# A change to a kernel

A Trainium2 kernel in Tile. Each change is traced through the code before it is run; then its result is given, and at the end why.

## The inputs

From the reference program:

~~~python
D_MODEL = 1024
BATCH = 1
SEQ = 1024
DEPTH = 1
HEAD_DIM = 64
GRID_W = 64
NA_HEADS = 8
NA_KH_MAX = 8
NA_KW = 16
NA_QCB = NA_KW
NA_SPAN = 2 * NA_KW
SW_HEADS = 8
SW_KV_HEADS = 2
SW_WINDOW = 128
SW_BLOCK = 128
T5_BUCKETS = 32
T5_MAX_DIST = 128
FFN_HIDDEN = -(-8 * D_MODEL // (3 * 256)) * 256
A_W = NA_HEADS * HEAD_DIM
B_QW = SW_HEADS * HEAD_DIM
B_KVW = SW_KV_HEADS * HEAD_DIM
IN_WIDTHS = [A_W, A_W, A_W, B_QW, B_KVW, B_KVW, D_MODEL, D_MODEL]
IN_WIDTH = sum(IN_WIDTHS)
IN_SPLITS = list(np.cumsum(IN_WIDTHS)[:-1])
RMS_EPS = 1e-6
NEG_INF = -1e30
kernel_name = "hybrid_natten_swa_gated_encoder_block"
_drawn_inputs = setup_inputs
def setup_inputs(seed: int = 0) -> dict:
    key = jax.random.key(seed)
    ks = jax.random.split(key, 18)
    f32 = jnp.float32
    def w(k, shape, fan_in):
        return jax.random.normal(k, shape, f32) * fan_in ** -0.5
    def gain(k, shape):
        return 1.0 + 0.05 * jax.random.normal(k, shape, f32)
    return {
        "x": jax.random.normal(ks[0], (BATCH, SEQ, D_MODEL), f32),
        "norm_mix": gain(ks[1], (DEPTH, D_MODEL)),
        "w_in": w(ks[2], (DEPTH, D_MODEL, IN_WIDTH), D_MODEL),
        "q_norm_a": gain(ks[3], (DEPTH, HEAD_DIM)),
        "k_norm_a": gain(ks[4], (DEPTH, HEAD_DIM)),
        "rpb_a": 0.1 * jax.random.normal(ks[5], (DEPTH, 2 * NA_KH_MAX - 1, 2 * NA_KW - 1, NA_HEADS), f32),
        "q_norm_b": gain(ks[6], (DEPTH, HEAD_DIM)),
        "k_norm_b": gain(ks[7], (DEPTH, HEAD_DIM)),
        "sink_b": 1.0 + 0.5 * jax.random.normal(ks[8], (DEPTH, SW_HEADS), f32),
        "t5_table": 0.1 * jax.random.normal(ks[9], (T5_BUCKETS, SW_HEADS), f32),
        "w_branch_a": w(ks[10], (DEPTH, A_W, D_MODEL), A_W),
        "w_branch_b": w(ks[11], (DEPTH, B_QW, D_MODEL), B_QW),
        "w_out": w(ks[12], (DEPTH, D_MODEL, D_MODEL), D_MODEL),
        "norm_ffn": gain(ks[13], (DEPTH, D_MODEL)),
        "w_gate": w(ks[14], (DEPTH, D_MODEL, FFN_HIDDEN), D_MODEL),
        "w_up": w(ks[15], (DEPTH, D_MODEL, FFN_HIDDEN), D_MODEL),
        "w_down": w(ks[16], (DEPTH, FFN_HIDDEN, D_MODEL), FFN_HIDDEN),
    }
def setup_inputs(seed=0):
    import zlib
    import numpy as np
    out = dict(_drawn_inputs(seed))
    spreads = {}
    factors = {'norm_mix': 5.489,
     'q_norm_a': 8.0,
     'k_norm_a': 8.0,
     'rpb_a': 6.878,
     'q_norm_b': 8.0,
     'k_norm_b': 8.0,
     'sink_b': 8.0,
     't5_table': 8.0,
     'norm_ffn': 6.508}
    for name, (base, spread) in spreads.items():
        noise = np.random.default_rng([zlib.crc32(name.encode()), seed]).standard_normal(out[name].shape)
        drawn = base * np.exp(spread * noise) if base else spread * noise
        out[name] = __import__('jax').numpy.asarray(drawn.astype(out[name].dtype))
    for name, factor in factors.items():
        out[name] = (out[name] * factor).astype(out[name].dtype)
    return out
~~~

## The kernel

This version passes the check below. Parts that the changes do not touch are left out, as marked.

~~~python
from contextlib import ExitStack
import numpy as np
import concourse.bass as bass
import concourse.tile as tile
from concourse import mybir
from concourse.masks import make_identity
from concourse._compat import with_exitstack
F32 = mybir.dt.float32
F32R = mybir.dt.float32r
AF = mybir.ActivationFunctionType
ALU = mybir.AluOpType
AX = mybir.AxisListType
T = 1024
D = 1024
FFN = 2816
HD = 64
NEG = -1e30
EPS = 1e-6
@with_exitstack
def block_kernel(ctx, tc, x, xt, small, w_in, rpb, t5, w_ba, w_bb, w_out, w_gate, w_up, w_down,
                 onehot, swmask, namask, out):
    nc = tc.nc
    P = 128
    cst = ctx.enter_context(tc.tile_pool(name="cst", bufs=1))
    big = ctx.enter_context(tc.tile_pool(name="big", bufs=1))
    wp = ctx.enter_context(tc.tile_pool(name="wp", bufs=1))
    psp = ctx.enter_context(tc.tile_pool(name="psp", bufs=1, space=bass.MemoryType.PSUM))
    drp = ctx.enter_context(tc.tile_pool(name="drp", bufs=1, space=bass.MemoryType.DRAM))
    ctx.enter_context(tc.manual_schedule(engines={mybir.EngineType.PE}))
    BANKS = {"pj": 3, "s": 2, "t": 2, "o": 1}
    RING = ("pj", "pj", "s", "s", "t", "t", "pj", "o")
    def bank(tag, name):
        return psp.tile([P, 512], F32, tag=tag, name=name, bufs=BANKS[tag])
    def f(ap):
        return ap.bitcast(F32)
    def split(hi, lo, src, eng=None):
        nc.scalar.copy(hi, src)
        (eng or nc.vector).tensor_tensor(lo, src, f(hi), ALU.subtract)
    NWU = 8
    def w_hi(name):
        return wp.tile([P, 512], F32R, tag="whi", name=name + "h", bufs=NWU)
    def w_lo(name):
        return wp.tile([P, 512], F32R, tag="wlo", name=name + "l", bufs=NWU)
    def w_stage(name):
        return wp.tile([P, 1024], F32, tag="wst", name=name + "s", bufs=2)
    def slot_u(nm, dt=F32):
        return big.tile([P, T], dt, tag="U", name=nm, bufs=8)
    def slot_v(nm, dt=F32):
        return big.tile([P, T], dt, tag="V", name=nm, bufs=8)
    def feature_tiles(nm):
        return (big.tile([P, 8, T], F32R, tag="Lh", name=nm + "h", bufs=1),
                big.tile([P, 8, T], F32R, tag="Ll", name=nm + "l", bufs=1))
    def half_cols(h):
        return slice(h * 512, h * 512 + 512)
    def tok(t):
        return slice(t * P, (t + 1) * P)
    ident = cst.tile([P, P], F32, name="ident")
    make_identity(nc, ident)
    mhalf = cst.tile([P, 8], F32, name="mhalf")
    nc.gpsimd.memset(mhalf, -0.5)
    cols = cst.tile([P, 28], F32, name="cols")
    gmix = cols[:, 0:8]
    gq = {"a": cols[:, 8:9], "b": cols[:, 10:11]}
    gk = {"a": cols[:, 9:10], "b": cols[:, 11:12]}
    nsink = cols[:, 12:20]
    gffn = cols[:, 20:28]
    def rsqrt_mean(dst, ss, n, width):
        nc.gpsimd.tensor_scalar(dst, ss, 1.0 / n, EPS, op0=ALU.mult, op1=ALU.add)
        nc.gpsimd.tensor_tensor(dst, dst, mhalf[:, :width], ALU.pow)
    hTh, hTl = feature_tiles("hT")
    xts = [(slot_u if i < 4 else slot_v)(f"x{i}") for i in range(8)]
    def load_x(i):
        nc.sync.dma_start(xts[i], x[tok(i), :])
    def norm_x(i):
        ss = cst.tile([P, 2], F32, tag="ss", name=f"ssm{i}", bufs=2)
        rs = cst.tile([P, 1], F32, tag="rs", name=f"rsm{i}", bufs=2)
        junk = slot_u(f"junk{i}")
        if i == 0:
            a, b = half_cols(0), half_cols(1)
            nc.scalar.activation(junk[:, a], xts[i][:, a], AF.Square, accum_out=ss[:, 0:1])
            nc.vector.tensor_tensor_reduce(junk[:, b], xts[i][:, b], xts[i][:, b], 1.0, 0.0,
                                           ALU.mult, ALU.add, ss[:, 1:2])
            nc.gpsimd.tensor_tensor(rs, ss[:, 0:1], ss[:, 1:2], ALU.add)
            rsqrt_mean(rs, rs, D, 1)
        else:
            nc.scalar.activation(junk, xts[i], AF.Square, accum_out=ss[:, 0:1])
            rsqrt_mean(rs, ss[:, 0:1], D, 1)
        nc.vector.tensor_scalar_mul(xts[i], xts[i], rs)
    def put_features(k, c, tp):
        nc.scalar.activation(hTh[:, k, c], tp, AF.Copy, scale=gmix[:, k:k + 1])
        nc.vector.scalar_tensor_tensor(hTl[:, k, c], tp, gmix[:, k:k + 1], f(hTh[:, k, c]),
                                       op0=ALU.mult, op1=ALU.subtract)
    def load_small():
        nc.sync.dma_start(cols, small)
        nc.vector.tensor_scalar_mul(nsink, nsink, -1.0)
        for b in "ab":
            nc.vector.tensor_scalar_mul(gq[b], gq[b], HD ** -0.5)
    def features(p):
        tps = [bank("st"[b // 2], f"tp{p}_{b}") for b in range(4)]
        for j in range(2):
            for k in range(8):
                nc.tensor.transpose(tps[k % 4][:, tok(2 * (k // 4) + j)], xts[2 * p + j][:, tok(k)], ident)
        for k in range(8):
            put_features(k, slice(p * 256, p * 256 + 256), tps[k % 4][:, (k // 4) * 256:(k // 4) * 256 + 256])
    warm = cst.tile([P, 1], F32, name="warm")
    nc.scalar.activation(warm, mhalf[:, 0:1], AF.Exp)
    load_x(0)
    load_x(1)
    load_small()
    o_dram = drp.tile([8 * P, T], F32, name="o_dram")
    swe = drp.tile([8, 512], F32, name="swe")
    nae = drp.tile([64, 744], F32, name="nae")
    vnat = drp.tile([2 * T, HD], F32, name="vnat")
    order = [("na", 0), ("sw", 0), ("na", 1), ("sw", 1), ("na", 2), ("na", 3)]
    def group_columns(kind, idx):
        if kind == "na":
            return ((128 * idx, 128), (512 + 128 * idx, 128), (1024 + 128 * idx, 128)), 2, 2
        return ((1536 + 256 * idx, 256), (2048 + 64 * idx, 64), (2176 + 64 * idx, 64)), 4, 1
    class GroupWeights:
        def __init__(self, gi, spare=()):
            self.gi, self.spare = gi, spare
            self.ranges = group_columns(*order[gi])[0]
            self.st, self.his, self.los = [], [], []
        def load(self, u):
            st = (self.spare[u - 2] if self.spare and u > 1 else w_stage(f"wg{self.gi}_{u}"))[:, :768]
            st = st.rearrange("p (k c) -> p k c", k=2)
            c0 = 0
            for off, w in self.ranges:
                nc.sync.dma_start(st[:, :, c0:c0 + w],
                                  w_in[0, u * 256:(u + 1) * 256, off:off + w].rearrange("(k p) c -> p k c", p=P))
                c0 += w
            self.st.append(st)
        def split(self, k):
            hi, lo = w_hi(f"wg{self.gi}_{k}"), w_lo(f"wg{self.gi}_{k}")
            split(hi[:, :384], lo[:, :384], self.st[k // 2][:, k % 2, :], nc.gpsimd if k % 2 and self.gi > 1 else nc.vector)
            self.his.append(hi)
            self.los.append(lo)
        def all(self):
            for u in range(4):
                self.load(u)
                self.split(2 * u)
                self.split(2 * u + 1)
            return self
    groups = {}
    ready = set()
    att = {}
    def pop(pending):
        if pending:
            pending.pop(0)()
            if len(pending) == 1:
                pending.pop(0)()
    def projection(gi, weights, pending, after=None):
        kind, idx = order[gi]
        ap = att["pool"]
        b = "a" if kind == "na" else "b"
        _, nq, nk = group_columns(kind, idx)
        nh, nqk = nq + nk, (nq + nk) * HD
        his, los = weights.his, weights.los
# ... lines 159 to 161 left out
        k1 = [slot_v(f"k1{gi}_{j}", F32R) for j in range(nk)]
        k2 = [slot_v(f"k2{gi}_{j}", F32R) for j in range(nk)]
        groups[gi] = (q, k1, k2, v)
        qns, late_v = [], []
        def layout(s0):
            sw = kind == "sw"
            def spot(tp, rows, j):
                return tp[rows, :].rearrange("p (r s c) -> p s r c", s=4, r=16)[:, j] if sw else tp[rows, tok(j)]
            def rows16(z):
                return z.rearrange("p (r x) -> p r x", r=16) if sw else z
            def put(z, rows):
                if not sw:
                    return z[rows, s0 * P:(s0 + 4) * P]
                return z[rows, :].rearrange("p (r h x) -> p r h x", r=16, h=2)[:, :, s0 // 4, :]
            def put_both(z, own, oth, src, g):
                nc.scalar.activation(put(z, own), rows16(src), AF.Copy, scale=g)
                nc.vector.scalar_tensor_tensor(put(z, oth), rows16(src), g, f(put(z, own)),
                                               op0=ALU.mult, op1=ALU.subtract)
            def pair(p_):
                tq = bank("pj", f"tq{gi}_{s0}_{p_}")
                for j in range(4):
                    nc.tensor.transpose(spot(tq, slice(0, P), j), qns[s0 + j][:, tok(p_)], ident)
                for e in range(2):
                    own, oth = slice(e * HD, e * HD + HD), slice(HD - e * HD, 2 * HD - e * HD)
                    put_both(q[2 * p_ + e], own, oth, tq[own, :], gq[b][own, :])
            def keys():
                tk = bank("pj" if gi else "o", f"tk{gi}_{s0}")
                for j in range(4):
                    nc.tensor.transpose(spot(tk, slice(0, nk * HD), j), qns[s0 + j][:, nq * HD:nqk], ident)
                for e in range(nk):
                    own, oth = slice(e * HD, e * HD + HD), slice(HD - e * HD, 2 * HD - e * HD)
                    put_both(k1[e], own, oth, tk[own, :], gk[b][own, :])
                    for c in ([slice(0, T)] if s0 and kind == "sw" else
                              [slice(s0 * P, s0 * P + 512)] if kind == "na" else []):
                        nc.sync.dma_start(f(k2[e][oth, c]), f(k1[e][own, c]))
                        nc.sync.dma_start(f(k2[e][own, c]), f(k1[e][oth, c]))
            def done():
                if s0 == 4:
                    if late_v:
                        split(v[0][:, :, 0, :], v[0][:, :, 1, :], late_v.pop())
                    ready.add(gi)
            return [keys] + [lambda p_=p_: pair(p_) for p_ in range(nq // 2)] + [done]
        for t in range(8):
            ps = bank("pj", f"pj{gi}_{t}")
            for k in range(8):
                lh, ll = hTh[:, k, tok(t)], hTl[:, k, tok(t)]
                nc.tensor.matmul(ps[:, :384], lh, his[k][:, :384], start=(k == 0), stop=False)
                nc.tensor.matmul(ps[:, :384], lh, los[k][:, :384], start=False, stop=False)
                nc.tensor.matmul(ps[:, :384], ll, his[k][:, :384], start=False, stop=(k == 7))
                if (t % 4, k) in ((0, 6), (1, 3), (2, 1)):
                    pop(pending)
                if after and t == 6 and k in (3, 7):
                    after.load(k // 4)
                if after and t == 7 and k:
                    after.split(k - 1)
                    if k in (2, 4):
                        after.load(k // 2 + 1)
                yield 0.489
            ss = ap.tile([P, 8], F32, tag="ss", name=f"ss{gi}_{t}", bufs=2)
            qn = ap.tile([P, 320], F32, tag="qn", name=f"qn{gi}_{t}", bufs=5)
            nc.scalar.activation(qn[:, :nqk], ps[:, :nqk], AF.Square)
            nc.vector.tensor_reduce(ss[:, :nh], qn[:, :nqk].rearrange("p (h e) -> p h e", e=HD),
                                    axis=AX.X, op=ALU.add)
            rsqrt_mean(ss[:, :nh], ss[:, :nh], HD, nh)
            if kind == "na":
                for j in range(nk):
                    split(v[j][:, t, 0, :], v[j][:, t, 1, :], ps[:, nqk + j * HD:nqk + j * HD + HD])
            else:
                vs = ap.tile([P, HD], F32, tag="vs", name=f"vs{gi}_{t}", bufs=2)
                nc.scalar.copy(vs, ps[:, nqk:384])
                dst = vnat[idx * T + t * 8:idx * T + t * 8 + 1, :]
                nc.sync.dma_start(bass.AP(dst.tensor, dst.offset, [[64 * HD, 16], [HD, 8], [1, HD]]), vs)
                if t == 7:
                    vr = slot_v(f"vr{gi}")[:, :512].rearrange("p (b e) -> p b e", e=HD)
                    nc.sync.dma_start(vr, vnat[idx * T:(idx + 1) * T, :].rearrange("(b p) e -> p b e", p=P))
                    late_v.append(vr)
            nc.vector.tensor_mul(qn[:, :nqk].rearrange("p (h e) -> p h e", e=HD),
                                 ps[:, :nqk].rearrange("p (h e) -> p h e", e=HD),
                                 ss[:, :nh].unsqueeze(2).to_broadcast([P, nh, HD]))
            qns.append(qn)
            if after and t == 7:
                after.split(7)
            if t % 4 == 3:
                pending += layout(t - 3)
    def load_units(nm, src, n):
        st = w_stage(nm).rearrange("p (k c) -> p k c", c=P)
        nc.sync.dma_start(st[:, :n, :], src.rearrange("(k p) c -> p k c", p=P))
        blocks = []
        for u in range(n // 4):
            hi, lo = w_hi(f"{nm}_{u}"), w_lo(f"{nm}_{u}")
            split(hi, lo, st[:, 4 * u:4 * u + 4, :].rearrange("p k c -> p (k c)"))
            blocks += [(hi[:, tok(kk)], lo[:, tok(kk)]) for kk in range(4)]
        return blocks
    def product(ps, blocks, mh, ml, c):
        n = len(blocks)
        for k, (wh, wl) in enumerate(blocks):
            nc.tensor.matmul(ps, wh, mh[k][:, c], start=(k == 0), stop=False)
            nc.tensor.matmul(ps, wh, ml[k][:, c], start=False, stop=False)
            nc.tensor.matmul(ps, wl, mh[k][:, c], start=False, stop=(k == n - 1))
            yield 0.648
    def run(gen):
        for _ in gen:
            pass
    hTh_k, hTl_k = [hTh[:, k] for k in range(8)], [hTl[:, k] for k in range(8)]
    def gate_weights(br, d):
        off = (2304, 3328)[br] + d * P
        return load_units(f"wg{br}{d}", w_in[0, :, off:off + P], 8)
    early = {}
    o_rows = {}
    def load_o(r):
        o_rows[r] = slot_u(f"oTh{r}", F32R), slot_v(f"oTl{r}", F32R)
        st = w_stage(f"ol{r}")
        nc.sync.dma_start(st, o_dram[tok(r), :])
        split(*o_rows[r], st)
    def filler(pending):
        for gi in range(1, len(order)):
# ... lines 278 to 281 left out
        for d, br in ((0, 1), (1, 1), (0, 0)):
            wg_next = None
            for half in range(2):
# ... lines 285 to 287 left out
                for k, cost in enumerate(product(pg, wg, hTh_k, hTl_k, half_cols(half))):
                    if (half, k) in ((0, 6), (1, 3), (2, 1)):
                        pop(pending)
                    yield cost
                if br:
                    raw = wp.tile([P, 512], F32, tag=("whi", "wlo")[half], name=f"graw{d}_{half}", bufs=NWU)
                    (nc.vector.tensor_copy if half else nc.scalar.copy)(raw, pg)
                    early[d, br, half] = raw
            wg = wg_next
    pending = []
    w0_stage = [slot_u("wst2"), slot_u("wst3")]
    weights = {gi: GroupWeights(gi, w0_stage if gi == 0 else ()) for gi in range(len(order))}
    norm_x(0)
    norm_x(1)
    idle = bank("o", "idle")
    for i in range(26):
        nc.tensor.transpose(idle[:, tok(i % 4)], ident, ident)
    features(0)
    for u in range(2):
        weights[0].load(u)
    load_x(2)
    for u in range(2, 4):
        weights[0].load(u)
    for k in range(8):
        weights[0].split(k)
    for i in range(3, 8):
        load_x(i)
    with tc.tile_pool(name="at", bufs=1) as ap:
        att["pool"] = ap
        first = projection(0, weights[0], pending, weights[1])
        for i, _ in enumerate(first):
            if i in (7, 23, 39):
                norm_x((i + 9) // 8)
                norm_x((i + 17) // 8)
            if i in (13, 28, 44):
                features((i + 4) // 16)
            if i == 30:
                for h in range(8):
                    src = rpb[h:h + 1, :, :]
                    nc.sync.dma_start(nae[8 * h:8 * h + 8, :].rearrange("p (a b) -> p a b", b=24),
                                      bass.AP(src.tensor, src.offset, [[1, 8], [31, 31], [1, 24]]))
        anti = ap.tile([P, P], F32, name="anti")
        nc.gpsimd.memset(anti, 0.0)
        nc.gpsimd.affine_select(out=anti, in_=anti, compare_op=ALU.not_equal, fill=1.0,
                                base=-(P - 1), pattern=[[1, P]], channel_multiplier=1)
        def window_table():
            oh = ap.tile([P, 512], F32, tag="bias", name="oh", bufs=2)
            swm = ap.tile([P, 512], F32, tag="bias", name="swm", bufs=2)
            t5s = ap.tile([P, 8], F32, name="t5s")
            nc.scalar.dma_start(oh[:32, :], onehot)
            nc.scalar.dma_start(swm[:8, :], swmask)
            nc.scalar.dma_start(t5s[:32, :], t5)
            pe = bank("t", "pswe")
            nc.tensor.matmul(pe[:8, :], t5s[:32, :8], oh[:32, :], start=True, stop=True)
            nc.vector.tensor_add(swm[:8, :], pe[:8, :], swm[:8, :])
            nc.sync.dma_start(swe, swm[:8, :])
        window_table()
        def bias_table(kind, h):
            raw = ap.tile([P, 384], F32, tag="braw", name=f"br{kind}{h}", bufs=1)
            if kind == "na":
                src, steps = nae[8 * h:8 * h + 1, 0:384], [[24, 16], [744, 8], [1, 384]]
            else:
                src, steps = swe[h:h + 1, 0:384], [[1, P], [1, 384]]
            nc.sync.dma_start(raw, bass.AP(src.tensor, src.offset, steps))
            bt = ap.tile([P, 768], F32, tag="bias", name=f"b{kind}{h}", bufs=2)
            if kind == "na":
                nc.sync.dma_start(bt, namask)
            pb = bank("t", f"pb{kind}{h}")
            nc.tensor.matmul(pb[:, :384], anti, raw, start=True, stop=True)
            if kind == "sw":
                nc.vector.tensor_copy(bt[:, :384], pb[:, :384])
                return lambda qb: bt[:, 128:384] if qb == 0 else (bt[:, 0:256] if qb == 7 else bt[:, 0:384])
            v = pb[:, :384].rearrange("p (a d b) -> p d a b", a=16, d=3)
            for o in (0, 384):
                nc.vector.tensor_add(
                    bt[:, o:o + 384].rearrange("p (d a b) -> p d a b", d=3, a=16), v,
                    bt[:, o:o + 384].rearrange("p (d a b) -> p d a b", d=3, a=16))
            return lambda qb: bt[:, 512:768] if qb == 0 else (bt[:, 384:640] if qb == 7 else bt[:, 0:384])
        heads = []
        for gi, (kind, idx) in enumerate(order):
# ... lines 368 to 371 left out
        def scores(hd, qb):
# ... lines 373 to 381 left out
            E = ap.tile([P, 388], F32, tag="E", name="E" + nm_, bufs=5)
            nm = ap.tile([P, 2], F32, tag="nm", name="nm" + nm_, bufs=5)
            sw = hd["kind"] == "sw"
            sk = nsink[:, hd["h"]:hd["h"] + 1]
            nc.vector.tensor_tensor_reduce(E[:, :n], s[:, :n], hd["bias"](qb), -1.0, sk if sw else 1e30,
                                           ALU.add, ALU.min, nm[:, 0:1])
# ... lines 388 to 395 left out
        def flip(hd, kb):
# ... lines 397 to 399 left out
            tp = bank("t", "tp" + nm_)
            for j, qq in enumerate(range(q0, q1 + 1)):
                ko = (kb - max(0, qq - 1)) * P
                nc.tensor.transpose(tp[:, tok(j)], hd["E"][qq][:, ko:ko + P], ident)
            ph = ap.tile([P, 384], F32R, tag="ph", name="ph" + nm_, bufs=4)
            pl = ap.tile([P, 384], F32R, tag="pl", name="pl" + nm_, bufs=4)
            split(ph[:, :n], pl[:, :n], tp[:, :n])
            hd["P"][kb] = (ph, pl)
        def store_half(hd, half):
            gi, e = hd["gi"], hd["hl"] % 2
            pair = (gi, hd["hl"] // 2)
            if pair not in of_tiles:
                of_tiles[pair] = ap.tile([P, T], F32, tag="of", name=f"of{gi}_{hd['hl']}", bufs=1)
            of = of_tiles[pair]
            own, oth = slice(e * HD, e * HD + HD), slice(HD - e * HD, 2 * HD - e * HD)
            O = hd["O"][half]
            if hd["kind"] == "na":
                dst, sh = of[own, half_cols(half)], lambda z: z
            else:
                dst = of[own, :].rearrange("p (s r c) -> p r s c", r=16, s=8)[:, 8 * half:8 * half + 8]
                sh = lambda z: z.rearrange("p (r s c) -> p r s c", r=8, s=8)
            nc.scalar.copy(dst, sh(O[oth, :]))
            nc.vector.tensor_add(dst, sh(O[own, :]), dst)
            if e == 1 and half == 1:
                row = ((0 if hd["kind"] == "na" else 4) + hd["h"] // 2) * P
                nc.sync.dma_start(o_dram[row:row + P, :], of)
# ... lines 426 to 444 left out
        done_chunks = [0.0, 0]
        def fill(target):
            done_chunks[0] = max(done_chunks[0], target)
            while done_chunks[1] < done_chunks[0]:
                if next(fill_it, None) is None:
                    done_chunks[1] = 1 << 30
                done_chunks[1] += 1
        steps = [(hd, qb) for hd in heads for qb in range(8)]
        n = len(steps)
        blocks = [(hd, kb) for hd in heads for kb in range(8)]
        LT, LP = 3, 5
# ... lines 456 to 460 left out
        for gi, (kind, _) in enumerate(order):
# ... lines 462 to 487 left out
    ypool = yp.enter_context(tc.tile_pool(name="yp", bufs=1))
    yT = ypool.tile([P, 8, T], F32, name="yT")
    sgs = {}
    def load_branch(d, br):
        return load_units(f"wb{br}{d}", (w_ba, w_bb)[br][0, :, tok(d)], 4)
    def gate(d, br):
        done = (d, br, 0) in early
        wg = None if done else gate_weights(br, d)
        for half in range(2):
            if not done:
                pg = bank(("pj", "s")[1 - br], f"pg{d}_{br}_{half}")
                run(product(pg, wg, hTh_k, hTl_k, half_cols(half)))
            else:
                pg = early[d, br, half]
            sg = ypool.tile([P, 512], F32, tag="sg", name=f"sg{d}_{br}_{half}", bufs=3)
            nc.scalar.activation(sg, pg, AF.Sigmoid)
            sgs[d, br, half] = sg
    def branch(d, br, halves=(0, 1)):
        if (d, br) not in branch_weights:
            branch_weights[d, br] = load_branch(d, br)
        wbr = branch_weights[d, br]
        oh_, ol_ = ([o_rows[4 * br + j][z] for j in range(4)] for z in range(2))
        for half in halves:
            c = half_cols(half)
            pb = bank("s" if (d, br) == (1, 1) else ("t", "t", "o", "pj")[2 - 2 * br + half], f"pb{d}_{br}_{half}")
            run(product(pb, wbr, oh_, ol_, c))
            sg = sgs.pop((d, br, half))
            if br == 1:
                nc.vector.tensor_mul(yT[:, d, c], pb, sg)
            else:
                nc.vector.tensor_mul(sg, pb, sg)
                nc.gpsimd.tensor_add(yT[:, d, c], yT[:, d, c], sg)
# ... lines 520 to 530 left out
        for br in (1, 0):
# ... lines 532 to 536 left out
        for half in range(2) if d == 7 else ((0, 1),):
# ... lines 538 to 543 left out
    x1_dram = drp.tile([D, T], F32, name="x1_dram")
    u_dram = drp.tile([77 * P, 512], F32, name="u_dram")
    x1 = [slot_v(f"x1_{m}") for m in range(8)]
    for m in range(8):
        nc.scalar.dma_start(x1[m], xt[tok(m), :])
    yh_k, yl_k = [yh[:, k] for k in range(8)], [yl[:, k] for k in range(8)]
    hp = ctx.enter_context(tc.tile_pool(name="hp", bufs=1))
    ones = hp.tile([P, P], F32, name="ones")
    nc.gpsimd.memset(ones, 1.0)
    rsb = [hp.tile([P, 512], F32, name=f"rsb{h}") for h in range(2)]
    LO, HI = half_cols(0), half_cols(1)
    sums = []
    def scratch(nm):
        return hp.tile([P, 512], F32, tag="S", name=nm, bufs=8)
    def scratch2(nm):
        return hp.tile([P, 1024], F32, tag="e4", name=nm, bufs=6)
    def w_stage2(nm):
        return hp.tile([P, 1024], F32, tag="wf", name=nm, bufs=2)
    def halves(z):
        return z[:, LO], z[:, HI]
    def ffn_norm(half, ss):
        for j in range(4):
            nc.tensor.matmul(ss[:, j:j + 1], sums[half][:, tok(j)], ones[:, 0:1], start=True, stop=True)
        rs = hp.tile([P, 4], F32, tag="rs", name=f"rs{half}", bufs=2)
        nc.vector.tensor_scalar(rs, ss[:, 0:4], 1.0 / D, EPS, op0=ALU.mult, op1=ALU.add)
        nc.gpsimd.tensor_tensor(rs, rs, mhalf[:, 0:4], ALU.pow)
        dg = scratch(f"dg{half}")
        for j in range(4):
            nc.vector.tensor_scalar_mul(dg[:, tok(j)], ident, rs[:, j:j + 1])
        return dg
    def spread_norm(half, dg, rb):
        for j in range(4):
            nc.tensor.matmul(rb[:, tok(j)], ones, dg[:, tok(j)], start=True, stop=True)
        nc.scalar.copy(rsb[half], rb)
# ... lines 578 to 580 left out
    def token_sums(j):
        b11, b12 = halves(x1[j])
        b21, b22 = halves(x1[j + 4])
        ta, tb = scratch2(f"ta{j}"), scratch2(f"tb{j}")
        t1, t2 = halves(ta)
        t3, t4 = halves(tb)
        nc.vector.tensor_tensor(t1, b12, b11, ALU.subtract)
        nc.vector.tensor_tensor(t2, b22, t1, ALU.subtract)
        nc.vector.tensor_tensor(t3, b22, b12, ALU.subtract)
        nc.vector.tensor_tensor(t4, b21, t2, ALU.subtract)
        return {6: t2, 7: t3, 5: t1, 3: b22, 4: t4}
# ... lines 592 to 594 left out
    for half in range(2):
# ... lines 596 to 621 left out
    fh = big.tile([P, 8, T], F32R, tag="Lh", name="mvh", bufs=1)
    fl = big.tile([P, 8, T], F32R, tag="Ll", name="mvl", bufs=1)
# ... lines 624 to 628 left out
    NF = FFN // P
    ORDER = (1, 5, 6, 2, 7, 3, 4)
# ... lines 631 to 635 left out
    class Seven:
        def __init__(self, nm, a, n):
            self.nm, self.n, self.w = nm, n, {}
            self.banks = sets[turn[0] % 2]
            turn[0] += 1
            (a11, a12), (a21, a22) = a
            s = [None] + [scratch(f"s{i}{nm}")[:, :n * P].rearrange("p (j c) -> p j c", c=P) for i in range(1, 5)]
            nc.vector.tensor_tensor(s[1], a21, a22, ALU.add)
            nc.vector.tensor_tensor(s[2], s[1], a11, ALU.subtract)
            nc.vector.tensor_tensor(s[3], a11, a21, ALU.subtract)
            nc.vector.tensor_tensor(s[4], a12, s[2], ALU.subtract)
            self.src = {1: a11, 2: a12, 3: s[4], 4: a22, 5: s[1], 6: s[2], 7: s[3]}
        def weights(self, p):
            hi, lo = w_hi(f"{self.nm}_{p}"), w_lo(f"{self.nm}_{p}")
            split(*(z[:, :self.n * P].rearrange("p (j c) -> p j c", c=P) for z in (hi, lo)), self.src[p])
            return hi, lo
# ... lines 652 to 663 left out
    def gate_up(i):
        st, st2 = w_stage(f"wg{i}_"), w_stage2(f"wu{i}_")
        for t, w in ((st, w_gate), (st2, w_up)):
            nc.sync.dma_start(t.rearrange("p (k c) -> p k c", c=P),
                              w[0, :, tok(i)].rearrange("(k p) c -> p k c", p=P))
        return Seven(f"f{i}", [[z.rearrange("p (j c) -> p j c", c=P) for z in halves(t)] for t in (st, st2)], 4)
    def gated(dst, src, half):
        nc.vector.tensor_mul(dst, src, rsb[half])
        nc.scalar.activation(dst, dst, AF.Silu)
        nc.vector.tensor_mul(dst, dst, rsb[half])
# ... lines 674 to 710 left out
    def in_turn(*gens):
        gens = list(gens)
        while gens:
            gens = [g for g in gens if next(g, gens) is not gens]
# ... lines 715 to 757 left out
def _shape_constants():
# ... lines 759 to 763 left out
    onehot = np.zeros((32, 512), np.float32)
    onehot[bucket, i] = 1.0
    swmask = np.zeros((8, 512), np.float32)
# ... lines 767 to 771 left out
    tiles = []
    for s, edge in ((3, False), (3, True)):
        win = np.clip(8 * s + c - 8, 0, 48)
        for d in (-1, 0, 1):
            col = 8 * (s + d) + c
            ok = rows_ok & (((col[None, :] >= win[:, None]) & (col[None, :] < win[:, None] + 16)) | edge)
            tiles.append(np.where(ok, 0.0, NEG).astype(np.float32))
    return onehot, swmask, np.ascontiguousarray(np.concatenate(tiles, axis=1))
_INS = ["x", "xt", "small", "w_in", "rpb_a", "t5_table", "w_branch_a", "w_branch_b", "w_out",
        "w_gate", "w_up", "w_down"]
def _small(inputs):
    parts = [np.asarray(inputs["norm_mix"])[0].reshape(8, 128).T]
    for name in ("q_norm_a", "k_norm_a", "q_norm_b", "k_norm_b"):
        parts.append(np.tile(np.asarray(inputs[name])[0], 2)[:, None])
    parts.append(np.broadcast_to(np.asarray(inputs["sink_b"]), (128, 8)))
    parts.append(np.asarray(inputs["norm_ffn"])[0].reshape(8, 128).T)
    return np.concatenate(parts, axis=1)
def kernel(**inputs):
# ... lines 790 to 793 left out
    def add(name, a):
        a = np.ascontiguousarray(a)
        arrays[f"in_{name}_dram"] = a
        args.append(nc.dram_tensor(f"in_{name}_dram", a.shape, mybir.dt.from_np(a.dtype), kind="ExternalInput").ap())
    for name in _INS:
        a = _small(inputs) if name == "small" else np.asarray(inputs["x" if name == "xt" else name])
        if name in ("x", "xt"):
            a = a[0].reshape(16, 8, 8, D).transpose(1, 0, 2, 3).reshape(T, D)
        if name == "xt":
            a = a.T
        if name == "rpb_a":
            padded = np.zeros((8, 31, 31), a.dtype)
            padded[:, 8:23, :] = a[0].transpose(2, 0, 1)
            a = padded
        add(name, a)
    for name, a in zip(("onehot", "swmask", "namask"), _shape_constants()):
        add(name, a)
    args.append(nc.dram_tensor("out_0_dram", (D, T), F32, kind="ExternalOutput").ap())
# ... lines 812 to 817 left out
~~~

## The check

Each version is built for the chip and then run in the instruction-level simulator with its race detector on. The run must end, and the outputs must be finite and agree with the reference within bounds. A version can fail by a data race, a semaphore race, a deadlock, NaN or inf, wrong values, a read of memory that it has not written, or a refusal by the build. The simulator fills memory that was never written with NaN and refuses most reads of bytes that still belong to an earlier tile. Tile gives a tile its slot at its first write; tiles of one tag take their slots in the order in which the code first writes them, while other ready work may be reordered; a deadlock over slots is found when the kernel is built.

## Change 1, to the kernel above

~~~diff
--- before.py
+++ after.py
@@ -17,7 +17,7 @@
 NEG = -1e30
 EPS = 1e-6
 @with_exitstack
-def block_kernel(ctx, tc, x, xt, small, w_in, rpb, t5, w_ba, w_bb, w_out, w_gate, w_up, w_down,
+def block_kernel(ctx, tc, xt, small, w_in, rpb, t5, w_ba, w_bb, w_out, w_gate, w_up, w_down,
                  onehot, swmask, namask, out):
     nc = tc.nc
     P = 128
@@ -67,46 +67,53 @@
     def rsqrt_mean(dst, ss, n, width):
         nc.gpsimd.tensor_scalar(dst, ss, 1.0 / n, EPS, op0=ALU.mult, op1=ALU.add)
         nc.gpsimd.tensor_tensor(dst, dst, mhalf[:, :width], ALU.pow)
+    ones = cst.tile([P, P], F32, name="ones")
+    nc.gpsimd.memset(ones, 1.0)
     hTh, hTl = feature_tiles("hT")
-    xts = [(slot_u if i < 4 else slot_v)(f"x{i}") for i in range(8)]
-    def load_x(i):
-        nc.sync.dma_start(xts[i], x[tok(i), :])
-    def norm_x(i):
-        ss = cst.tile([P, 2], F32, tag="ss", name=f"ssm{i}", bufs=2)
-        rs = cst.tile([P, 1], F32, tag="rs", name=f"rsm{i}", bufs=2)
-        junk = slot_u(f"junk{i}")
-        if i == 0:
-            a, b = half_cols(0), half_cols(1)
-            nc.scalar.activation(junk[:, a], xts[i][:, a], AF.Square, accum_out=ss[:, 0:1])
-            nc.vector.tensor_tensor_reduce(junk[:, b], xts[i][:, b], xts[i][:, b], 1.0, 0.0,
-                                           ALU.mult, ALU.add, ss[:, 1:2])
-            nc.gpsimd.tensor_tensor(rs, ss[:, 0:1], ss[:, 1:2], ALU.add)
-            rsqrt_mean(rs, rs, D, 1)
+    xts = [[(slot_v if c else slot_u)(f"x{c}_{j}").rearrange("p (k t) -> p k t", k=2) for j in range(4)]
+           for c in range(2)]
+    both_squares = slot_v("squares")
+    rows_rs = cst.tile([P, 8], F32, name="rows_rs")
+    rows_eps = cst.tile([P, 8], F32, name="rows_eps")
+    wide_rs = [cst.tile([P, 512], F32, name=f"wide_rs{c}") for c in range(2)]
+    def load_x(c, j, kk=None):
+        r = slice(256 * j, 256 * j + 256) if kk is None else tok(2 * j + kk)
+        dst = xts[c][j] if kk is None else xts[c][j][:, kk:kk + 1, :]
+        nc.sync.dma_start(dst, xt[r, half_cols(c)].rearrange("(k p) t -> p k t", p=P))
+    def feature(k, c):
+        x, s = xts[c][k // 2][:, k % 2, :], half_cols(c)
+        nc.scalar.activation(hTh[:, k, s], x, AF.Copy, scale=gmix[:, k:k + 1])
+        nc.vector.scalar_tensor_tensor(hTl[:, k, s], x, gmix[:, k:k + 1], f(hTh[:, k, s]),
+                                       op0=ALU.mult, op1=ALU.subtract)
+        if k == 0:
+            nc.scalar.activation(both_squares[:, s], x, AF.Square)
         else:
-            nc.scalar.activation(junk, xts[i], AF.Square, accum_out=ss[:, 0:1])
-            rsqrt_mean(rs, ss[:, 0:1], D, 1)
-        nc.vector.tensor_scalar_mul(xts[i], xts[i], rs)
-    def put_features(k, c, tp):
-        nc.scalar.activation(hTh[:, k, c], tp, AF.Copy, scale=gmix[:, k:k + 1])
-        nc.vector.scalar_tensor_tensor(hTl[:, k, c], tp, gmix[:, k:k + 1], f(hTh[:, k, c]),
-                                       op0=ALU.mult, op1=ALU.subtract)
+            if k % 2:
+                feature.junk = slot_u(f"junk{c}_{k}")
+            sq = feature.junk[:, half_cols(k % 2)]
+            nc.scalar.activation(sq, x, AF.Square)
+            nc.vector.tensor_add(both_squares[:, s], both_squares[:, s], sq)
+    def row_norm(c, ps):
+        d = slice(4 * c, 4 * c + 4)
+        for j in range(4):
+            nc.tensor.matmul(ps[:, j:j + 1], both_squares[:, tok(4 * c + j)], ones[:, 0:1], start=True, stop=True,
+                             skip_group_check=True)
+        nc.vector.tensor_scalar(rows_rs[:, d], ps, 1.0 / D, EPS, op0=ALU.mult, op1=ALU.add)
+        nc.vector.tensor_scalar(rows_eps[:, d], rows_rs[:, d], EPS, 1.0, op0=ALU.mult, op1=ALU.mult)
+        nc.gpsimd.tensor_tensor(rows_rs[:, d], rows_rs[:, d], mhalf[:, 0:4], ALU.pow)
+    def wide_norm(c, ps):
+        nc.tensor.matmul(ps, ones, both_squares[:, half_cols(c)], start=True, stop=True)
+        nc.vector.tensor_scalar(wide_rs[c], ps, 1.0 / D, EPS, op0=ALU.mult, op1=ALU.add)
+        nc.gpsimd.tensor_tensor(wide_rs[c], wide_rs[c], mhalf[:, 0:1].to_broadcast([P, 512]), ALU.pow)
     def load_small():
-        nc.sync.dma_start(cols, small)
+        nc.scalar.dma_start(cols, small)
         nc.vector.tensor_scalar_mul(nsink, nsink, -1.0)
         for b in "ab":
             nc.vector.tensor_scalar_mul(gq[b], gq[b], HD ** -0.5)
-    def features(p):
-        tps = [bank("st"[b // 2], f"tp{p}_{b}") for b in range(4)]
-        for j in range(2):
-            for k in range(8):
-                nc.tensor.transpose(tps[k % 4][:, tok(2 * (k // 4) + j)], xts[2 * p + j][:, tok(k)], ident)
-        for k in range(8):
-            put_features(k, slice(p * 256, p * 256 + 256), tps[k % 4][:, (k // 4) * 256:(k // 4) * 256 + 256])
     warm = cst.tile([P, 1], F32, name="warm")
     nc.scalar.activation(warm, mhalf[:, 0:1], AF.Exp)
-    load_x(0)
-    load_x(1)
     load_small()
+    load_x(0, 0, 0)
     o_dram = drp.tile([8 * P, T], F32, name="o_dram")
     swe = drp.tile([8, 512], F32, name="swe")
     nae = drp.tile([64, 744], F32, name="nae")
@@ -165,6 +172,17 @@
         qns, late_v = [], []
         def layout(s0):
             sw = kind == "sw"
+            def rev_put(z, own, oth, src, g):
+                if sw:
+                    def to(z, rows):
+                        return z[rows, :].rearrange("p (b r h x) -> p b r h x", b=8, r=2, h=2)[:, :, :, 1 - s0 // 4, :]
+                    src = src.rearrange("p (b r x) -> p b r x", b=8, r=2)[:, :, ::-1, ::-1]
+                else:
+                    def to(z, rows):
+                        return z[rows, s0 * P:(s0 + 4) * P].rearrange("p (b x) -> p b x", b=4)
+                    src = src.rearrange("p (b x) -> p b x", b=4)[:, :, ::-1]
+                nc.scalar.activation(to(z, own), src, AF.Copy, scale=g)
+                nc.vector.scalar_tensor_tensor(to(z, oth), src, g, f(to(z, own)), op0=ALU.mult, op1=ALU.subtract)
             def spot(tp, rows, j):
                 return tp[rows, :].rearrange("p (r s c) -> p s r c", s=4, r=16)[:, j] if sw else tp[rows, tok(j)]
             def rows16(z):
@@ -183,7 +201,7 @@
                     nc.tensor.transpose(spot(tq, slice(0, P), j), qns[s0 + j][:, tok(p_)], ident)
                 for e in range(2):
                     own, oth = slice(e * HD, e * HD + HD), slice(HD - e * HD, 2 * HD - e * HD)
-                    put_both(q[2 * p_ + e], own, oth, tq[own, :], gq[b][own, :])
+                    rev_put(q[2 * p_ + e], own, oth, tq[own, :], gq[b][own, :])
             def keys():
                 tk = bank("pj" if gi else "o", f"tk{gi}_{s0}")
                 for j in range(4):
@@ -201,34 +219,29 @@
                         split(v[0][:, :, 0, :], v[0][:, :, 1, :], late_v.pop())
                     ready.add(gi)
             return [keys] + [lambda p_=p_: pair(p_) for p_ in range(nq // 2)] + [done]
-        for t in range(8):
-            ps = bank("pj", f"pj{gi}_{t}")
-            for k in range(8):
-                lh, ll = hTh[:, k, tok(t)], hTl[:, k, tok(t)]
-                nc.tensor.matmul(ps[:, :384], lh, his[k][:, :384], start=(k == 0), stop=False)
-                nc.tensor.matmul(ps[:, :384], lh, los[k][:, :384], start=False, stop=False)
-                nc.tensor.matmul(ps[:, :384], ll, his[k][:, :384], start=False, stop=(k == 7))
-                if (t % 4, k) in ((0, 6), (1, 3), (2, 1)):
-                    pop(pending)
-                if after and t == 6 and k in (3, 7):
-                    after.load(k // 4)
-                if after and t == 7 and k:
-                    after.split(k - 1)
-                    if k in (2, 4):
-                        after.load(k // 2 + 1)
-                yield 0.489
+        def multiply(ps, t, k):
+            lh, ll = hTh[:, k, tok(t)], hTl[:, k, tok(t)]
+            nc.tensor.matmul(ps[:, :384], lh, his[k][:, :384], start=(k == 0), stop=False)
+            nc.tensor.matmul(ps[:, :384], lh, los[k][:, :384], start=False, stop=False)
+            nc.tensor.matmul(ps[:, :384], ll, his[k][:, :384], start=False, stop=(k == 7))
+        def finish(ps, t):
+            rs, eps = rows_rs[:, t:t + 1], rows_eps[:, t:t + 1]
             ss = ap.tile([P, 8], F32, tag="ss", name=f"ss{gi}_{t}", bufs=2)
             qn = ap.tile([P, 320], F32, tag="qn", name=f"qn{gi}_{t}", bufs=5)
             nc.scalar.activation(qn[:, :nqk], ps[:, :nqk], AF.Square)
             nc.vector.tensor_reduce(ss[:, :nh], qn[:, :nqk].rearrange("p (h e) -> p h e", e=HD),
                                     axis=AX.X, op=ALU.add)
-            rsqrt_mean(ss[:, :nh], ss[:, :nh], HD, nh)
+            nc.gpsimd.tensor_scalar(ss[:, :nh], ss[:, :nh], 1.0 / HD, eps, op0=ALU.mult, op1=ALU.add)
+            nc.gpsimd.tensor_tensor(ss[:, :nh], ss[:, :nh], mhalf[:, :nh], ALU.pow)
             if kind == "na":
                 for j in range(nk):
-                    split(v[j][:, t, 0, :], v[j][:, t, 1, :], ps[:, nqk + j * HD:nqk + j * HD + HD])
+                    src = ps[:, nqk + j * HD:nqk + j * HD + HD]
+                    nc.scalar.activation(v[j][:, t, 0, :], src, AF.Copy, scale=rs)
+                    nc.vector.scalar_tensor_tensor(v[j][:, t, 1, :], src, rs, f(v[j][:, t, 0, :]),
+                                                   op0=ALU.mult, op1=ALU.subtract)
             else:
                 vs = ap.tile([P, HD], F32, tag="vs", name=f"vs{gi}_{t}", bufs=2)
-                nc.scalar.copy(vs, ps[:, nqk:384])
+                nc.scalar.activation(vs, ps[:, nqk:384], AF.Copy, scale=rs)
                 dst = vnat[idx * T + t * 8:idx * T + t * 8 + 1, :]
                 nc.sync.dma_start(bass.AP(dst.tensor, dst.offset, [[64 * HD, 16], [HD, 8], [1, HD]]), vs)
                 if t == 7:
@@ -239,10 +252,54 @@
                                  ps[:, :nqk].rearrange("p (h e) -> p h e", e=HD),
                                  ss[:, :nh].unsqueeze(2).to_broadcast([P, nh, HD]))
             qns.append(qn)
+            return layout(t - 3) if t % 4 == 3 else []
+        if gi == 0:
+            late = None
+            for c in range(2):
+                banks = [bank(*z) for z in ((("pj", "pj0_0"), ("pj", "pj0_1"), ("pj", "pj0_2"), ("o", "pj0_3")),
+                                            (("s", "pj0_4"), ("s", "pj0_5"), ("t", "pj0_6"), ("t", "pj0_7")))[c]]
+                for k in range(8):
+                    for j in range(4):
+                        multiply(banks[j], 4 * c + j, k)
+                        yield 0.489
+                        if late and k * 4 + j == 2:
+                            row_norm(0, late[0][:, 384:388])
+                            for t, ps in enumerate(late):
+                                pending += finish(ps, t)
+                        if late and (k, j) in ((4, 0), (5, 1), (6, 2)):
+                            pop(pending)
+                    if c:
+                        if k in (4, 5, 6, 7):
+                            after.load(k - 4)
+                            after.split(k - 4)
+                late = banks
+            for k in range(4, 8):
+                after.split(k)
+            first_end.append(lambda: [pending.extend(finish(ps, 4 + j)) for j, ps in enumerate(late)])
+            first_end.append(late)
+            return
+        for t in range(8):
+            ps = bank("pj", f"pj{gi}_{t}")
+            for k in range(8):
+                multiply(ps, t, k)
+                if (t % 4, k) in ((0, 6), (1, 3), (2, 1)):
+                    pop(pending)
+                if after and t == 6 and k in (3, 7):
+                    after.load(k // 4)
+                if after and t == 7 and k:
+                    after.split(k - 1)
+                    if k in (2, 4):
+                        after.load(k // 2 + 1)
+                if gi == 1 and t == 0 and k == 0:
+                    row_norm(1, first_end[1][0][:, 384:388])
+                    first_end[0]()
+                if gi == 1 and t < 2 and k == 7:
+                    wide_norm(t, bank("pj", f"wide{t}"))
+                yield 0.489
+            pending += finish(ps, t)
             if after and t == 7:
                 after.split(7)
-            if t % 4 == 3:
-                pending += layout(t - 3)
+    first_end = []
     def load_units(nm, src, n):
         st = w_stage(nm).rearrange("p (k c) -> p k c", c=P)
         nc.sync.dma_start(st[:, :n, :], src.rearrange("(k p) c -> p k c", p=P))
@@ -266,7 +323,7 @@
     def gate_weights(br, d):
         off = (2304, 3328)[br] + d * P
         return load_units(f"wg{br}{d}", w_in[0, :, off:off + P], 8)
-    early = {}
+    early, scaled = {}, set()
     o_rows = {}
     def load_o(r):
         o_rows[r] = slot_u(f"oTh{r}", F32R), slot_v(f"oTl{r}", F32R)
@@ -291,45 +348,33 @@
                     yield cost
                 if br:
                     raw = wp.tile([P, 512], F32, tag=("whi", "wlo")[half], name=f"graw{d}_{half}", bufs=NWU)
-                    (nc.vector.tensor_copy if half else nc.scalar.copy)(raw, pg)
+                    nc.vector.tensor_mul(raw, pg, wide_rs[half])
                     early[d, br, half] = raw
+                    scaled.add((d, br, half))
             wg = wg_next
     pending = []
     w0_stage = [slot_u("wst2"), slot_u("wst3")]
     weights = {gi: GroupWeights(gi, w0_stage if gi == 0 else ()) for gi in range(len(order))}
-    norm_x(0)
-    norm_x(1)
     idle = bank("o", "idle")
     for i in range(26):
         nc.tensor.transpose(idle[:, tok(i % 4)], ident, ident)
-    features(0)
-    for u in range(2):
-        weights[0].load(u)
-    load_x(2)
-    for u in range(2, 4):
-        weights[0].load(u)
+    weights[0].load(0)
+    load_x(0, 0, 1)
+    load_x(0, 1)
+    weights[0].load(1)
+    load_x(0, 2)
+    weights[0].load(2)
+    load_x(0, 3)
+    weights[0].load(3)
+    for j in range(4):
+        load_x(1, j)
     for k in range(8):
         weights[0].split(k)
-    for i in range(3, 8):
-        load_x(i)
+        feature(k, 0)
+    for k in range(8):
+        feature(k, 1)
     with tc.tile_pool(name="at", bufs=1) as ap:
         att["pool"] = ap
-        first = projection(0, weights[0], pending, weights[1])
-        for i, _ in enumerate(first):
-            if i in (7, 23, 39):
-                norm_x((i + 9) // 8)
-                norm_x((i + 17) // 8)
-            if i in (13, 28, 44):
-                features((i + 4) // 16)
-            if i == 30:
-                for h in range(8):
-                    src = rpb[h:h + 1, :, :]
-                    nc.sync.dma_start(nae[8 * h:8 * h + 8, :].rearrange("p (a b) -> p a b", b=24),
-                                      bass.AP(src.tensor, src.offset, [[1, 8], [31, 31], [1, 24]]))
-        anti = ap.tile([P, P], F32, name="anti")
-        nc.gpsimd.memset(anti, 0.0)
-        nc.gpsimd.affine_select(out=anti, in_=anti, compare_op=ALU.not_equal, fill=1.0,
-                                base=-(P - 1), pattern=[[1, P]], channel_multiplier=1)
         def window_table():
             oh = ap.tile([P, 512], F32, tag="bias", name="oh", bufs=2)
             swm = ap.tile([P, 512], F32, tag="bias", name="swm", bufs=2)
@@ -342,22 +387,23 @@
             nc.vector.tensor_add(swm[:8, :], pe[:8, :], swm[:8, :])
             nc.sync.dma_start(swe, swm[:8, :])
         window_table()
+        for i, _ in enumerate(projection(0, weights[0], pending, weights[1])):
+            if i == 30:
+                for h in range(8):
+                    src = rpb[h:h + 1, :, :]
+                    nc.sync.dma_start(nae[8 * h:8 * h + 8, :].rearrange("p (a b) -> p a b", b=24),
+                                      bass.AP(src.tensor, src.offset, [[1, 8], [31, 31], [1, 24]]))
         def bias_table(kind, h):
+            bt = ap.tile([P, 768], F32, tag="bias", name=f"b{kind}{h}", bufs=2)
+            if kind == "sw":
+                src = swe[h:h + 1, 0:384]
+                nc.sync.dma_start(bt[:, :384], bass.AP(src.tensor, src.offset, [[1, P], [1, 384]]))
+                return lambda qb: bt[:, 128:384] if qb == 0 else (bt[:, 0:256] if qb == 7 else bt[:, 0:384])
             raw = ap.tile([P, 384], F32, tag="braw", name=f"br{kind}{h}", bufs=1)
-            if kind == "na":
-                src, steps = nae[8 * h:8 * h + 1, 0:384], [[24, 16], [744, 8], [1, 384]]
-            else:
-                src, steps = swe[h:h + 1, 0:384], [[1, P], [1, 384]]
-            nc.sync.dma_start(raw, bass.AP(src.tensor, src.offset, steps))
-            bt = ap.tile([P, 768], F32, tag="bias", name=f"b{kind}{h}", bufs=2)
-            if kind == "na":
-                nc.sync.dma_start(bt, namask)
-            pb = bank("t", f"pb{kind}{h}")
-            nc.tensor.matmul(pb[:, :384], anti, raw, start=True, stop=True)
-            if kind == "sw":
-                nc.vector.tensor_copy(bt[:, :384], pb[:, :384])
-                return lambda qb: bt[:, 128:384] if qb == 0 else (bt[:, 0:256] if qb == 7 else bt[:, 0:384])
-            v = pb[:, :384].rearrange("p (a d b) -> p d a b", a=16, d=3)
+            src = nae[8 * h:8 * h + 1, 0:384]
+            nc.sync.dma_start(raw, bass.AP(src.tensor, src.offset, [[24, 16], [744, 8], [1, 384]]))
+            nc.sync.dma_start(bt, namask)
+            v = raw.rearrange("p (a d b) -> p d a b", a=16, d=3)
             for o in (0, 384):
                 nc.vector.tensor_add(
                     bt[:, o:o + 384].rearrange("p (d a b) -> p d a b", d=3, a=16), v,
@@ -403,7 +449,8 @@
                 nc.tensor.transpose(tp[:, tok(j)], hd["E"][qq][:, ko:ko + P], ident)
             ph = ap.tile([P, 384], F32R, tag="ph", name="ph" + nm_, bufs=4)
             pl = ap.tile([P, 384], F32R, tag="pl", name="pl" + nm_, bufs=4)
-            split(ph[:, :n], pl[:, :n], tp[:, :n])
+            split(*(z[:, :n].rearrange("p (j i) -> p j i", i=P) for z in (ph, pl)),
+                  tp[:, :n].rearrange("p (j i) -> p j i", i=P)[:, :, ::-1])
             hd["P"][kb] = (ph, pl)
         def store_half(hd, half):
             gi, e = hd["gi"], hd["hl"] % 2
@@ -500,7 +547,11 @@
             else:
                 pg = early[d, br, half]
             sg = ypool.tile([P, 512], F32, tag="sg", name=f"sg{d}_{br}_{half}", bufs=3)
-            nc.scalar.activation(sg, pg, AF.Sigmoid)
+            if (d, br, half) in scaled:
+                nc.scalar.activation(sg, pg, AF.Sigmoid)
+            else:
+                nc.vector.tensor_mul(sg, pg, wide_rs[half])
+                nc.scalar.activation(sg, sg, AF.Sigmoid)
             sgs[d, br, half] = sg
     def branch(d, br, halves=(0, 1)):
         if (d, br) not in branch_weights:
@@ -548,9 +599,7 @@
         nc.scalar.dma_start(x1[m], xt[tok(m), :])
     yh_k, yl_k = [yh[:, k] for k in range(8)], [yl[:, k] for k in range(8)]
     hp = ctx.enter_context(tc.tile_pool(name="hp", bufs=1))
-    ones = hp.tile([P, P], F32, name="ones")
-    nc.gpsimd.memset(ones, 1.0)
-    rsb = [hp.tile([P, 512], F32, name=f"rsb{h}") for h in range(2)]
+    rsb = wide_rs
     LO, HI = half_cols(0), half_cols(1)
     sums = []
     def scratch(nm):
@@ -776,8 +825,8 @@
             col = 8 * (s + d) + c
             ok = rows_ok & (((col[None, :] >= win[:, None]) & (col[None, :] < win[:, None] + 16)) | edge)
             tiles.append(np.where(ok, 0.0, NEG).astype(np.float32))
-    return onehot, swmask, np.ascontiguousarray(np.concatenate(tiles, axis=1))
-_INS = ["x", "xt", "small", "w_in", "rpb_a", "t5_table", "w_branch_a", "w_branch_b", "w_out",
+    return onehot, swmask, np.ascontiguousarray(np.concatenate(tiles, axis=1)[::-1])
+_INS = ["xt", "small", "w_in", "rpb_a", "t5_table", "w_branch_a", "w_branch_b", "w_out",
         "w_gate", "w_up", "w_down"]
 def _small(inputs):
     parts = [np.asarray(inputs["norm_mix"])[0].reshape(8, 128).T]
@@ -797,10 +846,8 @@
         args.append(nc.dram_tensor(f"in_{name}_dram", a.shape, mybir.dt.from_np(a.dtype), kind="ExternalInput").ap())
     for name in _INS:
         a = _small(inputs) if name == "small" else np.asarray(inputs["x" if name == "xt" else name])
-        if name in ("x", "xt"):
-            a = a[0].reshape(16, 8, 8, D).transpose(1, 0, 2, 3).reshape(T, D)
         if name == "xt":
-            a = a.T
+            a = a[0].reshape(16, 8, 8, D).transpose(1, 0, 2, 3).reshape(T, D).T
         if name == "rpb_a":
             padded = np.zeros((8, 31, 31), a.dtype)
             padded[:, 8:23, :] = a[0].transpose(2, 0, 1)
~~~

### Trace

1. Hunks in order.
 - Signature: `x` goes.
 - Front end: `xts` becomes 4 U and 4 V tiles of `[P,2,512]`. `both_squares` takes a V slot. `rows_rs`, `rows_eps`, `wide_rs` and `ones` join `cst`. New functions are `feature`, `row_norm` and `wide_norm`.
 - `layout`: `rev_put` for q.
 - `projection`: `multiply`/`finish`, and a group-0 form over 8 banks ("pj" x3, "o", "s" x2, "t" x2).
 - `filler`/`gate`: gates are scaled by `wide_rs`.
 - Start order: `window_table` moves ahead of group 0, and `anti` goes.
 - `bias_table`, `flip` and `namask`: reversed query rows.
 - FFN: `rsb = wide_rs`. Host: only `xt`.

2. Host and loads. `_INS` now starts with "xt", then "small", matching the new signature. `xt` is the permuted x transposed to `[D, T]`, the same array as before. `load_x(c, j)` puts row 256j+128k+p at `[p, k, t]`, and `feature(k, c)` reads `xts[c][k // 2][:, k % 2, :]`, feature chunk k of half c. Tile x0_0 is filled by two loads, `load_x(0, 0, 0)` and `load_x(0, 0, 1)`, so both halves are written before use.

3. Squares. k=0 writes `both_squares[:, s]`. k=1 creates a junk tile and uses half 1; k=2 uses half 0 of that tile; k=3 makes a new one; k=7 makes the last. Every junk half that is read was written just before by `AF.Square`. No unwritten byte here.

4. U slots. First writes run x0_0, x0_1, x0_2, wst2, x0_3, wst3, junk0_1, junk0_3: eight. The ninth, junk0_5, needs a free slot; x0_0 is done after `feature(1, 0)`, whose work needs no later U tile. V: x1_0..3 and squares make five. `both_squares` is held until `wide_norm(1)`, at group 1, t=1, k=7. The printed V tiles of group 0 are four (k1, k2) and the definition of `v` is left out. With two more for `v` the live count is seven. Group 1 writes its keys only from t=4. No cycle in the printed lines.

5. Row statistics. `row_norm` multiplies `both_squares[:, tok(4 * c + j)]` (features by tokens) with `ones[:, 0:1]`, giving tokens on partitions, column j. The output is `late[0][:, 384:388]`, in the same bank as finished projection columns 0..383. Does `start=True` damage those? The Trainium skill's PSUM page states that `first_mm` clears bits, not data, and nothing accumulates into that bank afterwards: c=0's groups ended with `stop=(k == 7)`. Each of the four columns is a single matmul, so clearing bits between them is harmless. Readers of that bank (`AF.Square` and the rest) come after in the code on the same tile, and Tile orders them.

6. Algebra of the deferred norm. Features are now unscaled, so q' = q/rs. The wanted value is q'/sqrt(mean(q'^2) + EPS/rs^2), with 1/rs^2 = mean(x^2)+EPS. `rows_eps` is `rows_rs` before the power times EPS, computed ahead of the gpsimd `pow` that overwrites `rows_rs` in place. It is used as the second scalar in `finish`. V gets `scale=rs` in both hi and lo. The gates get `wide_rs`, whose matmul with all-ones gives the token sum on every partition. The arithmetic agrees. The gpsimd instructions touch only `rows_rs`, `ss` and `wide_rs`, all SBUF; the PSUM reads are on DVE and ACT.

7. Group 0 on PE. c=0 uses pj0_0..2 and "o". The earlier "o" tile is `idle`, finished by then. c=1 uses both "s" and both "t"; one "t" was `pswe`, released once DVE adds it into `swm`, which waits only on loads. At c=1, k=0, j=2: `row_norm(0)` needs `feature(7, 0)`, with no PE dependence. Then four `finish` calls append `layout(0)` = keys, one pair, done. Pops: (4,0) runs keys into "o", freed by `finish` of pj0_3; (5,1) runs pair into the fourth "pj" tile, freed by `finish` of pj0_0, then done. (6,2) finds an empty list.

8. qn has 5 slots: qn0_0..3 then qn0_4 at group 1. qn0_5 waits for the transposes of keys and pair, already earlier in the PE order. Group 1, t=0: qn0_4..7 and qn1_0 make five live. qn1_1 comes after t=1, k=7, and the second layout's pops are at (0,6) and (1,3), earlier. Here PE never waits on its own later instructions.

9. Group 1 "pj" order: pj1_0, wide0, pj1_1, tq0_4_0, wide1, pj1_2. At any point the older ones are released by `finish` or by `wide_norm`'s DVE read, neither of which needs a later matmul. `first_end[0]()` runs right after `row_norm(1, ...)`, so the s and t banks are emptied by non-PE work before any score tile wants them. The lambda's `late` is the c=1 list, assigned by `late = banks`.

10. Weight prefetch at c=1: k=4 load(0), split(0); k=5 load(1), split(1); k=6 load(2), split(2); k=7 load(3), split(3). "wst" has two slots. wg1_2 needs wg1_0, read by splits 0 and 1, both earlier. wg1_3 needs wg1_1, read by split(2) and split(3), and split(3) is written after load(3). Can that lock? split(3) needs wg1_1's data and whi/wlo slots from wg0_3, last read at c=1, k=3. It does not depend on load(3); the load is an SP DMA, and split(3) runs on ACT and DVE. It is ready while the load waits, so the slot comes free.

11. Reversal, neighbourhood heads. `rev_put` writes each 128 block with source `[:, :, ::-1]`, so score row i is query 127-i. The old bias row p was raw row 127-p through `anti`; now `v = raw...` is used directly and `namask` is `[::-1]` in rows. Row i thus gets the bias and mask of 127-i. `flip` reads the transposed E with `[:, :, ::-1]` per block, restoring order. The body of `scores` is partly left out; its printed bias and row minimum are per row and the sink per head, so indifferent to row order.

12. Reversal, window heads. The tq column is r*32 + x. The old position is r*64 + h*32 + x. Within a block of two r, reversing 128 maps (r, h, x) to (1-r, 1-h, 31-x). `rev_put` writes at `1 - s0 // 4` from a source reversed in r and x. First trip s0=0 goes to h=1, second s0=4 to h=0: both halves filled. Sample: r=0, h=0, x=0 lands at 64+32+31=127. Correct. Each operand has partition plus three dims with steps 64, -32, -1, and element steps are signed in use elsewhere (the VectorE pages name step -1).

13. Moved reads. `wide_rs` is written in group 1, before the gates that follow all groups in `filler`. Its later overwrite by `nc.scalar.copy(rsb[half], rb)` follows every gate in the printed order and is tracked as the same tile. `scaled` marks just the gates already multiplied, so none is scaled twice. `ones` exists from the start for `ffn_norm`. `anti` has no remaining printed user.

14. Space. `cst` gains wide_rs 4096, ones 512 and rows 64, and drops `ss`/`rs` 128. In the FFN phase `hp` drops 4608, so the total falls by 64. There the printed tiles come to about 226,600 bytes. During `at` they come to 172,032 (big, wp) plus about 39,100 plus 5,376, near 216,500, well below the FFN total that already fits. Some lines of the middle phase are left out.

15. Weighing. The riskiest new access is `row_norm` writing columns 384..387 of a bank whose other columns are still to be read. It closes on `stop=(k == 7)` before it, and on data surviving a bit clear. The load(3)/split(3) inversion closes on their independence. What remains is builder acceptance of `::-1` and `skip_group_check`, and the left-out lines. The forecast is that the version passes.

Verdict before the run: it passes the check (chance of passing: 82 in 100).

### Result

The version passed the check. It also gave the right result on a Trainium2 chip.

## Why change 1 passed

A near version deadlocked:

~~~text
DeadlockException: Deadlock detected!
Tile bna0_610 (needed by I-613, InstDMACopy from kernel.py::405) is waiting for a slot of tag 'bias' of pool 'at' (bufs=2); all of that tag's slots are held by oh_600, swm_601.
Tile brna1_856 (needed by I-857, InstDMACopy from kernel.py::404) is waiting for a slot of tag 'braw' of pool 'at' (bufs=1); all of that tag's slots are held by brna0_611.
Tile pswe_606 (needed by I-607, InstMatmult from kernel.py::392) is waiting for a slot of tag 't' of pool 'psp' (bufs=2); all of that tag's slots are held by pj0_6_381, pj0_7_382.
[cut]
~~~

From that version to this one:

~~~diff
--- before.py
+++ after.py
@@ -376,10 +376,4 @@
     with tc.tile_pool(name="at", bufs=1) as ap:
         att["pool"] = ap
-        for i, _ in enumerate(projection(0, weights[0], pending, weights[1])):
-            if i == 30:
-                for h in range(8):
-                    src = rpb[h:h + 1, :, :]
-                    nc.sync.dma_start(nae[8 * h:8 * h + 8, :].rearrange("p (a b) -> p a b", b=24),
-                                      bass.AP(src.tensor, src.offset, [[1, 8], [31, 31], [1, 24]]))
         def window_table():
             oh = ap.tile([P, 512], F32, tag="bias", name="oh", bufs=2)
@@ -394,4 +388,10 @@
             nc.sync.dma_start(swe, swm[:8, :])
         window_table()
+        for i, _ in enumerate(projection(0, weights[0], pending, weights[1])):
+            if i == 30:
+                for h in range(8):
+                    src = rpb[h:h + 1, :, :]
+                    nc.sync.dma_start(nae[8 * h:8 * h + 8, :].rearrange("p (a b) -> p a b", b=24),
+                                      bass.AP(src.tensor, src.offset, [[1, 8], [31, 31], [1, 24]]))
         def bias_table(kind, h):
             bt = ap.tile([P, 768], F32, tag="bias", name=f"b{kind}{h}", bufs=2)
~~~

The easiest break was tag "t", with `BANKS` of 2. Group 0 takes both slots for "pj0_6" and "pj0_7". They are freed only by `finish`, which reads `rows_rs` columns written from `row_norm(1, first_end[1][0][:, 384:388])`, PE matmuls issued in group 1.

`manual_schedule` holds PE to its written order. In the near version `window_table()` stands after the group-0 loop, so the "pswe" matmul precedes group 1. It waits for a "t" slot, and the matmuls leading to that slot's release stand behind it on PE. The message names this: pswe_606 waits while pj0_6_381 and pj0_7_382 hold "t". The other two entries likely follow: oh_600 and swm_601 stay held because the matmul and the add after it cannot run, so bna0_610 waits, and brna0_611 is not consumed.

Here `window_table()` stands before the loop: "pswe" takes a "t" slot first, and its release needs just three loads, one matmul and one DVE add. The rule comes from the code's PE order and the message. In the kernel before the change the late call was safe because group 0's projection used "pj" banks, each finished in its own trip, and the "t" banks held only feature transposes, which `put_features` reads without any later matmul.

The trace in hindsight. Step 7 decided it: "released once DVE adds it into `swm`, which waits only on loads". It did not say that the call's place before the loop is essential.

Step 6 is false: "touch only `rows_rs`, `ss` and `wide_rs`". Pool also reads `rows_eps` and `mhalf`; all are still SBUF.

Step 12 is false: "Each operand has partition plus three dims with steps 64, -32, -1". Those are the source's; the destination's are 128, 64, 1.

Step 9 is incomplete where it says the older "pj" tiles "are released by `finish` or by `wide_norm`'s DVE read". `tq0_4_0` is released by the ACT and DVE reads of `rev_put`, which also need no later matmul.

Step 4's "two more for v" is a guess at left-out lines; steps 11 and 14 also lean on unseen code. The space sums recount. The pass settles step 15's doubts about `::-1` and `skip_group_check`, and step 10's load(3)/split(3) order.

To carry over. When a projection's banks are held until statistics matmuls issued later on a manually ordered PE, check each PE instruction written in between for a tile of the same PSUM tag. Place such work before those banks are taken.
